# A change to a kernel

A Trainium2 kernel in raw Bass. Each change is traced through the code before it is run; then its result is given, and at the end why.

## The inputs

From the reference program:

~~~python
D_MODEL = 1024
BATCH = 1
SEQ = 256
DEPTH = 2
GRID_W = 64
NA_HEADS = 8
NA_HEAD_DIM = 64
NA_WIDTH = NA_HEADS * NA_HEAD_DIM
NA_WIN_R = 8
NA_WIN_C = 16
DA_HEADS = 4
DA_HEAD_DIM = 64
DA_V_DIM = 2 * DA_HEAD_DIM
DA_WIDTH = DA_HEADS * DA_V_DIM
MIX_WIDTH = NA_WIDTH + DA_WIDTH
IN_COLS = 4 * NA_WIDTH + 4 * DA_WIDTH
Q_BLOCK = 128
T5_BUCKETS = 32
T5_MAX_EXACT = 8
T5_MAX_DIST = 128
NORM_EPS = 1e-6
SUBLN_EPS = 1e-5
N_MEM = 256
N_MIXERS = 3
HEAD_DIM = 64
MIX_HEADS = 12
MIX_WIDTH_2 = MIX_HEADS * HEAD_DIM
XA_HEADS = 4
XA_WIDTH = XA_HEADS * HEAD_DIM
OUT_IN = MIX_WIDTH_2 + XA_WIDTH
ROPE_THETA = 500000.0
ROT_DIM = HEAD_DIM // 4
LN_EPS = 1e-5
RMS_EPS = 1e-6
DEEPNORM_ALPHA = (2.0 * DEPTH) ** 0.25
DEEPNORM_BETA = (8.0 * DEPTH) ** -0.25
NSA_KV_HEADS = 4
NSA_GROUP = MIX_HEADS // NSA_KV_HEADS
NSA_KV_WIDTH = NSA_KV_HEADS * HEAD_DIM
CMP_LEN = 32
CMP_STRIDE = 16
CMP_HIDDEN = 128
SEL_BLOCK = 64
SEL_TOPK = 16
WINDOW = 512
NSA_QBLOCK = 32
MLA_Q_RANK = 256
MLA_V = 64
def setup_inputs(seed=0):
    out = dict(first_inputs(seed))
    for name, value in second_inputs(seed + 1).items():
        if name != "x":
            out[name + "_2"] = value
    return out
def setup_inputs(seed=0):
    import zlib
    import numpy as np
    out = dict(_drawn_inputs(seed))
    spreads = {}
    factors = {'norm_g': 3.612,
     'na_rpb': 4.175,
     'subln_g': 8.0,
     'final_g': 4.54,
     'nsa_cmp_pe_2': 5.167,
     'mla_q_norm_2': 8.0,
     'mla_kv_norm_2': 8.0,
     'moe_b_grp_2': 7.693,
     'moe_b_exp_2': 6.194}
    for name, (base, spread) in spreads.items():
        noise = np.random.default_rng([zlib.crc32(name.encode()), seed]).standard_normal(out[name].shape)
        drawn = base * np.exp(spread * noise) if base else spread * noise
        out[name] = __import__('jax').numpy.asarray(drawn.astype(out[name].dtype))
    for name, factor in factors.items():
        out[name] = (out[name] * factor).astype(out[name].dtype)
    return out
~~~

## The kernel

This version passes the check below. Parts that the changes do not touch are left out, as marked.

~~~python
import math
from contextlib import ExitStack
import concourse.bass as bass
import numpy as np
from concourse import mybir
F32 = mybir.dt.float32
F32R = mybir.dt.float32r
I32 = mybir.dt.int32
ALU = mybir.AluOpType
ACT = mybir.ActivationFunctionType
AX = mybir.AxisListType
P = 128
S = 256
D = 1024
NC = D // P
NEG = -1.0e30
LOW = -3.0e38
DEPTH = 2
# ... lines 19 to 23 left out
GROUP = {what: group for group, names in (
    ("clear", "rw_clear kc_clear ec_clear vb_clear kr_clear"),
    ("rope", "rope_q rope_kc rope_kr rope_qM"),
# ... lines 27 to 33 stand in the diff
        self.new, self.sems, self.level, self.at, self.counting = new, {}, {}, {}, True
    def sem(self, name):
# ... lines 36 to 38 left out
    def after(self, what, key=None):
        if self.counting:
            return self.at.get((what, key), (None, 0))
        return self.at[what, key]
# ... lines 43 to 56 left out
    def up(self, *events, by=1):
        name = f"{GROUP.get(events[0][0], events[0][0])}_{self.name}"
        n = self.signals.level[name] = self.signals.level.get(name, 0) + by
        for what, key in events:
            self.signals.at[what, key] = (name, n)
        return self.signals.sem(name), by
    def step(self):
        return self.up(("step", None))
    def own(self):
        return f"step_{self.name}", self.signals.level.get(f"step_{self.name}", 0)
    def wait_ge(self, name, value):
        if name is not None and self.seen.get(name, 0) < value:
            self.seen[name] = value
            self.op.wait_ge(self.signals.sem(name), value)
class Psum:
    def __init__(self, banks, signals):
        self.banks, self.signals, self.of = banks, signals, {}
# ... lines 74 to 76 left out
    def take(self, ring, key):
        i = self.next.get(ring, 0)
        self.next[ring] = i + 1
        return self.put(ring[i % len(ring)], key)
    def put(self, bank, key):
        room = (None, 0)
# ... lines 83 to 86 left out
    def tile(self, key):
        return self.of[key] if key in self.of else self.banks[0]
def build_program(nc, T, out):
    with ExitStack() as ctx:
        def sb(name, shape, dt=F32):
# ... lines 92 to 95 left out
        after = sig.after
        psum = Psum([whole(ctx.enter_context(nc.psum_tensor(f"ps{i}", [P, 512], F32))) for i in range(8)], sig)
        take, tile = psum.take, psum.tile
        A, TR, O = (0, 1, 2, 3), (4, 5), (6, 7)
        shared = [("hT", [P, NC, S]), ("xn", [P, 2, D]), ("vy", [P, 4, D]), ("qk", [P, 16, S]), ("nat", [P, 3072])] + \
                 [(f"e{i}", [P, 2, S]) for i in range(4)] + [(f"p{i}", [P, 2, S]) for i in range(2)] + [(f"w{n}{i}", [P, 2048]) for i in range(NPAIR) for n in ("hi", "lo")]
        with ExitStack() as first:
            rounded = {n: whole(first.enter_context(nc.sbuf_tensor(n + "_r", shape, F32R))) for n, shape in shared}
        plain = {n: whole(sb(n, shape)) for n, shape in shared}
        hT, xn, vy, qk, nat = (plain[n] for n in ("hT", "xn", "vy", "qk", "nat"))
        hT_r, xn_r, vy_r, qk_r, nat_r = (rounded[n] for n in ("hT", "xn", "vy", "qk", "nat"))
        vv, y, y_r = vy[:, 0:2, :], vy[:, 2:4, :], vy_r[:, 2:4, :]
        x, sg, gb = whole(sb("x", [P, 2, D])), whole(sb("sg", [P, 2, D])), whole(sb("gb", [P, 2, D]))
        v5, mkT, mv = whole(sb("v5", [P, 4, 384])), whole(sb("mkT", [P, 2, 2, S])), whole(sb("mv", [P, 2, 2, S]))
        small, st = whole(sb("small", [P, 1024])), whole(sb("st", [P, 1536]))
        ident, caus = whole(sb("ident", [P, P])), whole(sb("caus", [P, S]))
        sbz = [whole(sb(f"sb{i}", [P, 2, S])) for i in range(3)]
# ... lines 113 to 123 left out
        def stat(n):
            cols["st"] += n
            assert cols["st"] <= 1536
            return st[:, cols["st"] - n:cols["st"]]
        def keep(n):
            cols["small"] += n
            assert cols["small"] <= 1024
            return small[:, cols["small"] - n:cols["small"]]
# ... lines 132 to 137 stand in the diff
        def w_unit(key, pieces, n, chunks, split=True, wide=False, at=None, room=()):
            U[key] = len(units)
# ... lines 140 to 146 left out
        def by_rows(key, src, c0, n, wide=False):
# ... lines 148 to 156 left out
        def by_cols(key, src, c0, n, split=True):
# ... lines 158 to 273 left out
        def pair_view(u):
            unit = units[u]
            return [m[:, 0:unit["chunks"] * unit["n"]].rearrange("p (c n) -> p c n", n=unit["n"]) for m in pairs[unit["pair"]]]
        def split_hi(e, u):
            unit = units[u]
            n = unit["chunks"] * unit["n"]
            for ev in unit["pair_room"]:
                e.wait_ge(*after(*ev))
            e.wait_ge(*after("landed", u))
            hi, w = pairs[unit["pair"]][0][:, 0:n], slots[unit["slot"]][:, 0:n]
            if e.name == "pool":
                e.op.tensor_scalar(hi, w, 1.0, None, ALU.mult).then_inc(*e.up(("w_hi", u)))
            else:
                e.op.activation(hi, w, ACT.Copy).then_inc(*e.up(("w_hi", u)))
        def split_lo(e, u):
            unit = units[u]
            n = unit["chunks"] * unit["n"]
            hi, lo = (m[:, 0:n] for m in pairs[unit["pair"]])
            e.wait_ge(*after("w_hi", u))
            e.op.tensor_tensor(lo, slots[unit["slot"]][:, 0:n], hi.bitcast(F32), ALU.subtract).then_inc(
                *e.up(("w_lo", u), ("taken", u)))
# ... lines 295 to 301 left out
        def pe_turn(e, tag, src, part, ready):
            e.wait_ge(*ready)
            for c2 in range(4 * part, 4 * part + 4, 2):
                ps, room = take(TR, (tag, "turn", c2))
                e.wait_ge(*room)
                for i in range(2):
                    for t in range(2):
                        tr = e.op.transpose(ps[:, (2 * i + t) * P:(2 * i + t + 1) * P], src[:, t, (c2 + i) * P:(c2 + i + 1) * P], ident)
                tr.then_inc(*e.up(("mm", (tag, "turn", c2))))
        def act_turn(e, tag, part, gain=None):
            for c2 in range(4 * part, 4 * part + 4, 2):
                ps = tile((tag, "turn", c2))
                e.wait_ge(*after("mm", (tag, "turn", c2)))
                if gain is None:
                    e.op.activation(hT_r[:, c2:c2 + 2, :], ps.rearrange("p (c s) -> p c s", c=2), ACT.Copy).then_inc(*e.up(("x_hi", (tag, c2))))
                    continue
                for c in (c2, c2 + 1):
                    e.op.activation(hT_r[:, c, :], ps[:, (c - c2) * S:(c - c2 + 1) * S], ACT.Copy, scale=gain[:, c:c + 1]).then_inc(
                        *e.up(("x_hi", (tag, c2))))
        def dve_turn(e, tag, lo, part, gain=None):
            lo4 = lo.rearrange("p t (c s) -> p c t s", s=P)
            for c2 in range(4 * part, 4 * part + 4, 2):
                ps = tile((tag, "turn", c2))
                e.wait_ge(*after("x_hi", (tag, c2)))
                done = (("x_lo", (tag, c2)), ("free", (tag, "turn", c2)))
                if gain is None:
                    e.op.tensor_tensor(lo4[:, c2:c2 + 2], ps.rearrange("p (c t s) -> p c t s", c=2, t=2),
                                       hT_r[:, c2:c2 + 2, :].bitcast(F32).rearrange("p c (t s) -> p c t s", t=2),
                                       ALU.subtract).then_inc(*e.up(*done))
                    continue
                for c in (c2, c2 + 1):
                    e.op.scalar_tensor_tensor(
                        out=lo4[:, c], in0=ps[:, (c - c2) * S:(c - c2 + 1) * S].rearrange("p (t s) -> p t s", t=2),
                        scalar=gain[:, c:c + 1], in1=hT_r[:, c, :].bitcast(F32).rearrange("p (t s) -> p t s", t=2),
                        op0=ALU.mult, op1=ALU.subtract).then_inc(*e.up(*done))
        def hi_of(c, t=None):
# ... lines 338 to 344 stand in the diff
                u = U[key + (i,)] if parts > 1 else U[key]
                hi_w, lo_w = pair_view(u)
                if before:
                    before(i)
                e.wait_ge(*after("w_lo", u))
                for t in range(2):
                    if i == 0:
                        bank[t], room = take(A, (tag, t))
                        e.wait_ge(*room)
                    ops = [p for k in range(nch) for c in (nch * i + k,) for p in
                           ((hi_of(c, t), hi_w[:, k, :]), (hi_of(c, t), lo_w[:, k, :]), (lo_of(lo, c, t), hi_w[:, k, :]))]
# ... lines 356 to 361 stand in the diff
                hi_w, lo_w = pair_view(u)
                ps, room = take(A, (tag, i))
                e.wait_ge(*room)
                e.wait_ge(*after("w_lo", u))
                for m in range(2):
                    cs = slice(m * P, (m + 1) * P)
                    pe_group(e, ps[:, m * S:(m + 1) * S],
                             [p for c in range(NC) for p in
                              ((hi_w[:, c, cs], hi_of(c)), (hi_w[:, c, cs], lo_of(lo, c)), (lo_w[:, c, cs], hi_of(c)))],
                             ("mm", (tag, i)), ("used", u))
        def evac(e, out_ap, in_ap, event, key, scale=None):
            e.wait_ge(*after("mm", key))
            if e.name == "act":
                return e.op.activation(out_ap, in_ap, ACT.Copy, scale=1.0 if scale is None else scale).then_inc(*e.up(event, ("free", key)))
            if scale is None:
                return e.op.tensor_copy(out_ap, in_ap).then_inc(*e.up(event, ("free", key)))
            return e.op.tensor_scalar(out_ap, in_ap, scale, None, ALU.mult).then_inc(*e.up(event, ("free", key)))
        def pool_rsqrt(e, out_ap, in_ap, mul, eps, ready, event):
            e.wait_ge(*ready)
            n = in_ap.shape[1]
            e.op.tensor_scalar(out_ap, in_ap, mul, eps, ALU.mult, ALU.add).then_inc(*e.step())
            e.wait_ge(*after("mhalf"))
            e.wait_ge(*e.own())
            return e.op.tensor_tensor(out_ap, out_ap, mhalf[:, 0:n], ALU.pow).then_inc(*e.up(event))
        def pool_pow(e, out_ap, in_ap, ready, event):
            e.wait_ge(*ready)
# ... lines 388 to 401 stand in the diff
                                      op0=ALU.add, op1=ALU.add).then_inc(*e.up(("ssum", tag)))
        def pool_x_rstd(e, tag):
            pool_pow(e, rms[tag]["rstd"], rms[tag]["both"], after("ssum", tag), ("rstd", tag))
# ... lines 405 to 438 left out
        def pe_scores(e, jobs):
            banks = []
# ... lines 441 to 478 left out
                                     stop=(kc == 1 and j["final"]), tile_position=(0, o))
# ... lines 480 to 516 left out
        def act_exponentials(e, jobs):
            for j, p, x in part_list(jobs):
                key = (j["tag"], j["s"], x)
                e.wait_ge(*after("z", key))
                E = j["tiles"][p]
# ... lines 522 to 621 left out
                        e.op.scalar_tensor_tensor(out=y[:, t, c], in0=ps[:, t, :], scalar=j["rstd"][:, t:t + 1], in1=sg[:, t, c],
                                                  op0=ALU.mult, op1=ALU.mult).then_inc(*e.up(("y_rows", j["tag"]), ("free", key)))
# ... lines 624 to 644 left out
                        e.op.tensor_tensor(j["rstd"], j["rstd"], j["r"][0], ALU.mult).then_inc(*e.up(("o_rstd", (j["tag"], j["s"]))))
# ... lines 646 to 675 left out
        def first_jobs(l):
            tag, jobs = ("f", l), []
            accs = [dict(c=c, gate=sg[:, c // 2, 256 * (c % 2):256 * (c % 2) + 256]) for c in range(4)]
            for h in range(8):
                o, c = 64 * (h % 2), h // 2
                jobs.append(dict(
                    parts=[(lambda t, o=o, c=c: qk[o:o + 64, c, t * P:(t + 1) * P], qk[o:o + 64, 4 + c, :])],
                    bias=lambda t, h=h: na_bias[:, h, 2 - 2 * t:6 - 2 * t, :].rearrange("p m k -> p (m k)"),
                    causal=False, v=lambda kc, h=h: vv[:, kc, 64 * h:64 * h + 64], acc=accs[c], o=o, gate=None,
                    ready=[("proj", (tag, 0, w)) for w in ("act", "dve")], bias_ready=[("na_bias", l)]))
            for h in range(4):
                jobs.append(dict(
                    parts=[(lambda t, s=s, h=h: qk[64 * s:64 * s + 64, 8 + h, t * P:(t + 1) * P],
# ... lines 689 to 691 left out
                    ready=[("proj", (tag, 1, w)) for w in ("act", "dve")], bias_ready=[("v5", None)]))
            return plan(tag, [g for c in range(4) for g in ([jobs[8 + c]], jobs[2 * c:2 * c + 2])], gb[:, 1, :])
        JOBS = {("f", l): first_jobs(l) for l in range(DEPTH)}
        def x_ready(l):
# ... lines 696 to 709 stand in the diff
                    pe_cols(e, (tag, "g", a), ("g", l, a), xn_r, 2)
                if a == 0 and l == 0:
                    e.wait_ge(*after("t5"))
                    for h in range(4):
                        ps, room = take(A, ("u5", h))
                        e.wait_ge(*room)
# ... lines 716 to 723 stand in the diff
                if late and i:
                    for c2 in range(4, 8, 2):
                        e.wait_ge(*after("x_lo", ((tag, "y"), c2)))
                else:
# ... lines 728 to 762 stand in the diff
                    for m in range(DEPTH):
                        e.wait_ge(*after("lam_d", m))
                        e.op.activation(lam[m]["e2"], lam[m]["d2"], ACT.Exp).then_inc(*e.up(("lam_e", m)))
                    for h in (0, 2):
                        evac(e, u5[:, 512 * h:512 * h + 512], tile(("u5", h)), ("u5", h), ("u5", h), scale=-1.0)
# ... lines 768 to 778 stand in the diff
            uo = U["out", l, 0, 0]
            split_hi(e, uo + 2)
# ... lines 781 to 806 stand in the diff
                        li = 0.8 - 0.6 * math.exp(-0.3 * m)
# ... lines 808 to 816 left out
                    for h in (1, 3):
                        evac(e, u5[:, 512 * h:512 * h + 512], tile(("u5", h)), ("u5", h), ("u5", h), scale=-1.0)
# ... lines 819 to 829 stand in the diff
            dve_attention(e, JOBS[tag])
            dve_turn(e, (tag, "y"), y_r, 1)
# ... lines 832 to 834 left out
            for half in range(2):
                c = slice(512 * half, 512 * half + 512)
                for t in range(2):
# ... lines 838 to 847 stand in the diff
                for m in range(DEPTH):
                    li = 0.8 - 0.6 * math.exp(-0.3 * m)
                    e.op.tensor_scalar(sub[:, 128 * m:128 * m + 128], sub[:, 128 * m:128 * m + 128], 1.0 - li, None, ALU.mult).then_inc(
# ... lines 851 to 853 left out
                e.op.dma_start(scr, u5).then_inc(*e.up(("u5_out", None), by=16))
                e.wait_ge(*after("u5_out"))
                e.op.dma_start(v5, bass.AP(scr.tensor, 127, [[2047, P], [512, 4], [1, 384]])).then_inc(*e.up(("v5", None), by=16))
# ... lines 857 to 859 left out
            for r in range(2):
                for h in range(8):
                    e.op.dma_start(na_bias[64 * r:64 * r + 64, h],
                                   bass.AP(rscr.tensor, ((l * 8 + h) * 7 + 1 - r) * 128 + 63,
                                           [[2 * 8 * 7 * 128 - 1, 64], [128, 6], [1, 64]])).then_inc(*e.up((f"na_raw{l}", None), by=16))
            e.wait_ge(*after("consts"))
            e.wait_ge(*after(f"na_raw{l}"))
            for h in range(8):
                e.op.tensor_tensor(na_bias[:, h], nam.unsqueeze(1).broadcast_to([P, 6, 64]), na_bias[:, h], ALU.subtract).then_inc(
# ... lines 869 to 871 left out
            for t in range(2):
                gv = sg[:, t, 512:1024].rearrange("p (h d) -> p h d", h=4)
                e.op.tensor_tensor(gv, gv, sub[:, 128 * l:128 * l + 128].unsqueeze(1).broadcast_to([P, 4, 128]), ALU.mult).then_inc(
                    *e.up(("gain", tag)))
            split_both(e, U["out", l, 0, 0])
# ... lines 877 to 898 stand in the diff
        def rope(e, t, view, heads, half, f0, tmp, trig_t, rows, event, to=None):
            sn = trig[0:rows, trig_t, 0, f0:f0 + half].unsqueeze(1).broadcast_to([rows, heads, half])
            cs = trig[0:rows, trig_t, 1, f0:f0 + half].unsqueeze(1).broadcast_to([rows, heads, half])
# ... lines 902 to 904 left out
            for o, i0, i1 in ((0, a, cs), (1, b, sn), (2, a, sn), (3, b, cs)):
                e.op.tensor_tensor(tm[o], i0, i1, ALU.mult).then_inc(*e.step())
# ... lines 907 to 942 left out
        def cross_jobs(l, ready):
            accs = [dict(c=c, gate=None) for c in (6, 7)]
            jobs = [dict(parts=[(lambda t, o=64 * (h % 2), c=h // 2: xqT[o:o + 64, c, t * P:(t + 1) * P], mkT[64 * (h % 2):64 * (h % 2) + 64, l, h // 2, :])],
                         bias=None, causal=False, v=lambda kc, h=h: mv[:, l, kc, 64 * h:64 * h + 64], acc=accs[h // 2], o=64 * (h % 2), gate=None,
                         ready=ready, bias_ready=[]) for h in range(4)]
# ... lines 948 to 950 left out
        xqT = v5.rearrange("p h m -> p (h m)")[:, 0:512].rearrange("p (c s) -> p c s", c=2)
        QN = nat[:, 0:2560].rearrange("p (t n) -> p t n", t=2)
        kc = qk[:, 10:16, :].rearrange("p a b -> p (a b)")[:, 0:5 * 272].rearrange("p (h s) -> p h s", h=5)
        gates = sg[:, 0, 700:772].rearrange("p (t n) -> p t n", t=2)
# ... lines 955 to 960 left out
        EC = xn[:, 1, 0:768].rearrange("p (t h n) -> p t h n", t=2, n=32)
# ... lines 962 to 972 left out
        def nsa_jobs():
            accs = [dict(c=c, gate=None, first=lambda e, ps, c=c: pe_compressed(e, ps, c)) for c in range(6)]
            ready = [("qT", i) for i in range(5)] + [("kvw", None)]
# ... lines 976 to 1012 left out
        def pe_flips(e, tag, src, dst_chunks, waits, taken=()):
            for c2 in range(0, dst_chunks, 2):
# ... lines 1015 to 1019 left out
                for i in range(min(2, dst_chunks - c2)):
                    for t in range(2):
# ... lines 1022 to 1035 stand in the diff
            for j in range(2):
                ps, room = take(A, ("cmp", j))
                e.wait_ge(*room)
                banks.append(ps)
            for i in range(2):
                e.wait_ge(*after("landed", U["cmp", i]))
                e.wait_ge(*after("kc", i))
# ... lines 1043 to 1076 left out
            banks = []
# ... lines 1078 to 1102 left out
        def act_mem(e, l, k):
            if k == "mk":
                evac(e, mkT[:, l], tile(("mk", l)).rearrange("p (c s) -> p c s", c=2), ("mk", l), ("mk", l))
            else:
                evac(e, mv[:, l, 0, :], tile(("mv", (l, 0)))[:, 0:S], ("mv", (l, 0)), ("mv", (l, 0)))
# ... lines 1108 to 1130 stand in the diff
                    for j in range(2):
                        e.wait_ge(*after("mm", ("cmp", j)))
                        e.op.activation(hb[:, j:j + 1], tile(("cmp", j))[:, 64:65], ACT.Copy).then_inc(*e.step())
                        e.wait_ge(*e.own())
                        e.op.activation(hid[:, 80 * j:80 * j + 64], tile(("cmp", j))[:, 0:64], ACT.Silu, bias=hb[:, j:j + 1]).then_inc(
# ... lines 1136 to 1138 left out
            for k in range(2):
# ... lines 1140 to 1142 left out
                else:
                    split_hi(e, U["ngate",])
                    split_hi(e, U["xq", 0, 0])
# ... lines 1146 to 1154 stand in the diff
                    e.wait_ge(*after("vb_clear"))
                    for i in range(4):
                        o = tile("vb")[32 * i:32 * i + 15, 0:192].rearrange("p (c d) -> p c d", c=3)
                        inst = e.op.activation(vb[32 * i:32 * i + 15, :, 64 * i:64 * i + 64], o, ACT.Copy)
                    inst.then_inc(*e.up(("vb", None), ("free", "vb")))
# ... lines 1160 to 1167 stand in the diff
            for c2 in (2, 6):
                evac(e, memT[:, c2:c2 + 2, :], tile(("memT", c2)).rearrange("p (c s) -> p c s", c=2), ("memT", c2), ("memT", c2))
# ... lines 1170 to 1179 left out
        def act_out(e, n):
            u = U["out", n, 0, 0]
# ... lines 1182 to 1200 stand in the diff
            rope(e, 0, kcn[0:15, :].rearrange("p (h d) -> p h d", h=4), 4, 8, 0, rope_room(sg[:, 1, 512:1024], 0, 32), 2, 15, ("rope_kc", None))
            split_lo(e, U["nkv", 1, 1])
            split_lo(e, U["ngate",])
            split_lo(e, U["xq", 0, 0])
# ... lines 1205 to 1210 stand in the diff
            mx, sm = ([m[:, 12 * t:12 * t + 12] for t in range(2)] for m in (cmx, csm))
            e.wait_ge(*after("ec_clear"))
            for g2 in range(2):
# ... lines 1214 to 1218 left out
                for t in range(2):
                    for G in range(2):
                        inst = e.op.tensor_tensor(EC[:, t, 6 * G + g2:6 * G + g2 + 5:2, 0:15],
# ... lines 1222 to 1269 left out
        norm = {(l, j): dict(mv=stat(4), var=stat(2), rstd=stat(2), bs=bn[l] if j == 0 else [stat(12) for _ in range(2)]) for l in range(DEPTH) for j in range(2)}
# ... lines 1271 to 1286 left out
                    e.op.scalar_tensor_tensor(out=x[:, t, c], in0=src[:, t, c], scalar=n["rstd"][:, t:t + 1], in1=gb[:, 1, c],
                                              op0=ALU.mult, op1=ALU.add).then_inc(*e.up(("x2", (tag, h))))
# ... lines 1289 to 1327 left out
            def turned(i):
                for c2 in range(4 * i, 4 * i + 4, 2):
                    e.wait_ge(*after("x_lo", ("mla", c2)))
# ... lines 1331 to 1395 left out
            evac(e, xqT, tile((("xq", 1), 0)).rearrange("p (c s) -> p c s", c=2), ("xqT", 1), (("xq", 1), 0), scale=0.125)
# ... lines 1397 to 1476 left out
        W = tail[:, 616:1024]
        used = {"W": 0}
# ... lines 1479 to 1490 left out
        part, beats = sbz2[:, 0:256], sbz2[:, 256:416].rearrange("p (s j i) -> p s j i", j=4, i=4)
# ... lines 1492 to 1678 left out
            evac(e, part, tile((tag, "part"))[:, 0:S], ("part", l), (tag, "part"))
# ... lines 1680 to 1760 left out
            e.op.tensor_reduce(most, tile(key)[:, 32:48], AX.X, ALU.max).then_inc(*e.up(("step", None), ("free", key)))
# ... lines 1762 to 1950 left out
            overflow(e, 1, n, pe_over)
# ... lines 1952 to 1957 stand in the diff
                act_first(e, l)
            e.wait_ge(*after("gain", ("f", 1)))
            e.op.dma_start(gb[:, 0, :], T["final_g"].partition_broadcast(P)).then_inc(*e.up(("final_g", None), by=16))
            act_final(e)
            act_nsa(e)
# ... lines 1963 to 1969 left out
        def act_router(e, l):
            if l == 0:
                e.wait_ge(*after("rw_clear"))
            for dst, src in ((rw[:, :, 0:4], T["moe_w_grp_2"][l].rearrange("(c p) n -> p c n", p=P)),
# ... lines 1974 to 1977 left out
                e.op.dma_start(dst, src).then_inc(*e.up((f"router{l}", None), by=16))
        def vector_program(e):
# ... lines 1980 to 1988 left out
            overflow(e, 1, n, dve_over)
# ... lines 1990 to 1995 stand in the diff
            e.op.memset(kc, 0.0).then_inc(*e.up(("kc_clear", None)))
# ... lines 1997 to 2003 left out
        def sync_program(e):
            for h in range(2):
                c = slice(512 * h, 512 * h + 512)
                e.op.dma_start(x[:, :, c], T["x"][0].rearrange("(t p) d -> p t d", p=P)[:, :, c]).then_inc(*e.up((f"x_in{h}", None), ("x_in", h), by=16))
# ... lines 2008 to 2028 left out
        def fetch(e, u0, u1, values_of=None):
# ... lines 2030 to 2072 left out
    lo = np.clip(col - 8, 0, 48)[:, None]
# ... lines 2074 to 2118 left out
~~~

## The check

Each version is built for the chip and then run in the instruction-level simulator with its race detector on. The run must end, and the outputs must be finite and agree with the reference within bounds. A version can fail by a data race, a semaphore race, a deadlock, NaN or inf, wrong values, a read of memory that it has not written, or a refusal by the build. The simulator fills memory that was never written with NaN and refuses most reads of bytes that still belong to an earlier tile.

## Change 1, to the kernel above

~~~diff
--- before.py
+++ after.py
@@ -27,7 +27,7 @@
     ("nsa", "q_rows kc kvw gates xqT memT mk mv qT kcn kcT vb hid mem_read ec_diff ec_exp EC pcT trig angles"),
     ("mla", "cn cn_q cn_kv c_sq c_rstd cT kr krT kr_all QM qM kM vM"),
     ("lam", "lam_d lam_e lam u5"),
-    ("norm", "ssq ssum rstd ln_rstd moments centred"),
+    ("norm", "ssq ssum rstd ln_rstd moments centred rB rstd_diag g_scaled"),
     ("route", "ge_diff ge_exp comb sel16 count Sel SelG")) for what in names.split()}
 class Signals:
     def __init__(self, new):
@@ -132,6 +132,7 @@
         mhalf, nam, cmadd, cmone, ng, inv = keep(24), keep(64), keep(32), keep(32), keep(16), keep(24)
         lamv, t5, posf, qg = keep(512), keep(4), keep(3), keep(3)
         lam_junk = [keep(64) for _ in range(2)]
+        one, fg = keep(1), keep(8)
         warm = stat(1)
         sub = gb[:, 0, 0:256]
         units, U = [], {}
@@ -338,7 +339,7 @@
             return hT_r[:, c, :] if t is None else hT_r[:, c, t * P:(t + 1) * P]
         def lo_of(lo, c, t=None):
             return lo[:, :, c * P:(c + 1) * P] if t is None else lo[:, t, c * P:(c + 1) * P]
-        def pe_rows(e, tag, key, lo, n, parts=2, before=None):
+        def pe_rows(e, tag, key, lo, n, parts=2, before=None, amid=None):
             nch = NC // parts
             bank = {}
             for i in range(parts):
@@ -356,6 +357,8 @@
                     for k, (a, b) in enumerate(ops):
                         mm = e.op.matmul(bank[t][:, 0:n], a, b, start=(i == 0 and k == 0), stop=(i == parts - 1 and k == len(ops) - 1))
                     mm.then_inc(*e.up(("mm", (tag, t)), ("used", u)))
+                    if amid and i + t == 0:
+                        amid()
         def pe_cols(e, tag, key, lo, count):
             for i in range(count):
                 u = U[key + (i,)]
@@ -388,14 +391,35 @@
             e.wait_ge(*after("mhalf"))
             e.op.tensor_tensor(out_ap, in_ap, mhalf[:, 0:in_ap.shape[1]], ALU.pow).then_inc(*e.up(event))
         rms = {t: dict(ssq=stat(4), both=stat(2), rstd=stat(2)) for t in (0, 1, "final")}
-        def act_x_squares(e, tag, ready):
-            for h in range(2):
-                e.wait_ge(*ready[h])
-                for t in range(2):
-                    e.wait_ge(*e.own())
-                    inst = e.op.activation(sbz[2].rearrange("p a b -> p (a b)"), x[:, t, 512 * h:512 * h + 512], ACT.Square,
-                                           scale=1.0 / math.sqrt(D), accum_out=rms[tag]["ssq"][:, 2 * h + t:2 * h + t + 1])
-                    inst.then_inc(*(e.step() if h + t < 2 else e.up(("ssq", tag))))
+        rows_B, diag_rstd = sbz[0][:, 0, :], sbz[1][:, 0, :].rearrange("p (t q) -> p t q", t=2)
+        rq = stat(2)
+        def dve_rstd_diag(e, tag):
+            e.wait_ge(*after("ident"))
+            e.wait_ge(*after("rstd", tag))
+            for t in range(2):
+                e.op.tensor_scalar(diag_rstd[:, t, :], ident, rms[tag]["rstd"][:, t:t + 1], None, ALU.mult).then_inc(*e.up(("rstd_diag", tag)))
+        def pe_rstd_row(e, tag):
+            ps, room = take(TR, (tag, "rB"))
+            e.wait_ge(*room)
+            e.wait_ge(*after("one"))
+            e.wait_ge(*after("rstd_diag", tag))
+            for t in range(2):
+                mm = e.op.matmul(ps[:, t * P:(t + 1) * P], one.broadcast_to([P, P]), diag_rstd[:, t, :], start=True, stop=True)
+            mm.then_inc(*e.up(("mm", (tag, "rB"))))
+        def act_rstd_row(e, tag):
+            evac(e, rows_B, tile((tag, "rB"))[:, 0:S], ("rB", tag), (tag, "rB"))
+        def dve_cols(e, out_ap, in_ap, scale, events):
+            n = in_ap.shape[1] // S
+            row = rows_B.unsqueeze(1).broadcast_to([P, n, S]) if n > 1 else rows_B
+            in_ap = in_ap.rearrange("p (c s) -> p c s", c=n) if n > 1 else in_ap
+            e.op.scalar_tensor_tensor(out=out_ap, in0=in_ap, scalar=scale, in1=row, op0=ALU.mult, op1=ALU.mult).then_inc(*e.up(*events))
+        def act_x_squares(e, tag, h, ready):
+            e.wait_ge(*ready)
+            for t in range(2):
+                e.wait_ge(*e.own())
+                inst = e.op.activation(sbz[2].rearrange("p a b -> p (a b)"), x[:, t, 512 * h:512 * h + 512], ACT.Square,
+                                       scale=1.0 / math.sqrt(D), accum_out=rms[tag]["ssq"][:, 2 * h + t:2 * h + t + 1])
+                inst.then_inc(*e.up(("ssq", tag), ("step", None)))
         def dve_x_sum(e, tag):
             e.wait_ge(*after("ssq", tag))
             e.op.scalar_tensor_tensor(out=rms[tag]["both"], in0=rms[tag]["ssq"][:, 0:2], scalar=1e-6, in1=rms[tag]["ssq"][:, 2:4],
@@ -696,14 +720,18 @@
             return [after("x_in", h) if l == 0 else after("x_res", (l - 1, h)) for h in range(2)]
         def pe_first(e, l):
             tag = ("f", l)
-            e.wait_ge(*after("ident"))
-            for part in range(2):
-                pe_turn(e, tag, xn, part, after("xn", (tag, part)))
+            if l == 0:
+                e.wait_ge(*after("ident"))
+                pe_turn(e, tag, x, 0, x_ready(0)[0])
             def turned(i):
                 for c2 in range(4 * i, 4 * i + 4, 2):
                     e.wait_ge(*after("x_lo", (tag, c2)))
             for a in range(2):
-                pe_rows(e, (tag, "v", a), ("v", l, a), xn_r, 512, before=None if a else turned)
+                if a:
+                    pe_rows(e, (tag, "v", a), ("v", l, a), xn_r, 512)
+                else:
+                    pe_rows(e, (tag, "v", a), ("v", l, a), xn_r, 512, before=turned, amid=lambda: pe_turn(e, tag, x, 1, x_ready(l)[1]))
+                    pe_rstd_row(e, l)
                 if a:
                     pe_rows(e, (tag, "g", a), ("g", l, a), xn_r, 512)
                 else:
@@ -716,8 +744,10 @@
                         pe_group(e, ps, [(t5[0:32, h:h + 1].broadcast_to([32, P]), oneh[0:32, :])], ("mm", ("u5", h)))
                 pe_cols(e, (tag, "qk", a), ("qk", l, a), xn_r, 4)
             pe_attention(e, JOBS[tag])
-            pe_out(e, l, ("f", l), lambda i: pe_turn(e, (tag, "y"), y, 1, after("y_rows", tag)) if i else None, late=True)
-        def pe_out(e, n, tag, turn, late):
+            after_this = "nsa" if l else ("f", l + 1)
+            pe_out(e, l, ("f", l), lambda i: pe_turn(e, (tag, "y"), y, 1, after("y_rows", tag)) if i else None, late=True,
+                   ahead=lambda: pe_turn(e, after_this, x, 0, x_ready(l + 1)[0]))
+        def pe_out(e, n, tag, turn, late, ahead=None):
             def ready(i):
                 if late:
                     turn(i)
@@ -728,35 +758,45 @@
                     for c in range(4 * i, 4 * i + 4):
                         e.wait_ge(*after("y_lo", (tag, c)))
             for half in range(2):
-                pe_rows(e, (tag, "out", half), ("out", n, half), y_r, 512, before=None if half else ready)
+                pe_rows(e, (tag, "out", half), ("out", n, half), y_r, 512, before=(lambda i: ahead() if i and ahead else None) if half else ready)
         def act_first(e, l):
             tag = ("f", l)
-            act_x_squares(e, l, x_ready(l))
             u0 = U["v", l, 0, 0]
-            split_hi(e, u0)
-            split_hi(e, u0 + 1)
             if l == 0:
                 e.wait_ge(*after("ident"))
+                act_turn(e, tag, 0, gain=ng[:, 0:8])
+                split_hi(e, u0)
+                act_turn(e, tag, 1, gain=ng[:, 0:8])
+                split_hi(e, u0 + 1)
+                for h in range(2):
+                    act_x_squares(e, l, h, x_ready(l)[h])
             else:
+                act_x_squares(e, l, 0, x_ready(l)[0])
+                split_hi(e, u0)
+                e.wait_ge(*after("used", U["out", l - 1, 1, 0]))
+                act_turn(e, tag, 0, gain=ng[:, 8 * l:8 * l + 8])
+                split_hi(e, u0 + 1)
+                act_x_squares(e, l, 1, x_ready(l)[1])
                 e.wait_ge(*after("mm", ((("f", l - 1), "out", 1), 1)))
-            for part in range(2):
-                act_turn(e, tag, part, gain=ng[:, 8 * l:8 * l + 8])
+                act_turn(e, tag, 1, gain=ng[:, 8 * l:8 * l + 8])
+            act_rstd_row(e, l)
             for a in range(2):
                 uv, ug, uq = U["v", l, a, 0], U["g", l, a, 0], U["qk", l, a, 0]
                 split_hi(e, uv + 2)
                 split_hi(e, uv + 3)
-                evac(e, vv[:, 0, 512 * a:512 * a + 512], tile(((tag, "v", a), 0)), ("proj", (tag, a, "act")), ((tag, "v", a), 0))
+                e.wait_ge(*after("rstd", l))
+                evac(e, vv[:, 0, 512 * a:512 * a + 512], tile(((tag, "v", a), 0)), ("proj", (tag, a, "act")), ((tag, "v", a), 0),
+                     scale=rms[l]["rstd"][:, 0:1])
                 for i in range(2):
                     split_hi(e, ug + i + 2)
                     if not a:
-                        key = ((tag, "g", a), i)
-                        e.wait_ge(*after("mm", key))
-                        e.op.activation(sg[:, i, 0:512], tile(key), ACT.Silu).then_inc(*e.up(("proj", (tag, a, "act")), ("free", key)))
+                        e.wait_ge(*after("g_scaled", (tag, i)))
+                        e.op.activation(sg[:, i, 0:512], sg[:, i, 0:512], ACT.Silu).then_inc(*e.up(("proj", (tag, a, "act"))))
                 if a:
                     for t in range(2):
                         key = ((tag, "g", a), t)
                         e.wait_ge(*after("mm", key))
-                        e.op.activation(sg[:, t, 512:1024], tile(key), ACT.Silu).then_inc(
+                        e.op.activation(sg[:, t, 512:1024], tile(key), ACT.Silu, scale=rms[l]["rstd"][:, t:t + 1]).then_inc(
                             *e.up(("proj", (tag, a, "act")), ("silu", tag), ("free", key)))
                     e.op.activation(warm, mhalf[:, 0:1], ACT.Exp).then_inc(*e.step())
                 if a == 0 and l == 0:
@@ -768,11 +808,6 @@
                 for i in range(4):
                     if not (a and i >= 2):
                         split_hi(e, uq + i + 2)
-                    if i % 2 == 0:
-                        key = ((tag, "qk", a), i)
-                        c = 8 * a + 2 * i
-                        evac(e, qk[:, c:c + 2, :], tile(key).rearrange("p (c s) -> p c s", c=2), ("proj", (tag, a, "act")), key,
-                             scale=-0.125 if i < 2 else None)
             e.wait_ge(*after("mm", ((tag, "qk", 1), 3)))
             act_attention(e, JOBS[tag])
             act_turn(e, (tag, "y"), 1)
@@ -781,26 +816,26 @@
             split_hi(e, uo + 3)
         def dve_first(e, l):
             tag = ("f", l)
-            dve_x_sum(e, l)
-            e.wait_ge(*after("rstd", l))
-            if l:
-                e.wait_ge(*after("mm", (((("f", l - 1), "qk", 1), 3))))
-            for h in range(2):
-                c = slice(512 * h, 512 * h + 512)
-                for t in range(2):
-                    e.op.tensor_scalar(xn[:, t, c], x[:, t, c], rms[l]["rstd"][:, t:t + 1], None, ALU.mult).then_inc(*e.up(("xn", (tag, h))))
-            u0 = U["v", l, 0, 0]
-            split_lo(e, u0)
-            e.wait_ge(*after("ident"))
-            for part in range(2):
-                dve_turn(e, tag, xn_r, part, gain=ng[:, 8 * l:8 * l + 8])
+            if l == 0:
+                e.wait_ge(*after("ident"))
+                dve_turn(e, tag, xn_r, 0, gain=ng[:, 0:8])
+                split_lo(e, U["v", 0, 0, 0])
+                dve_turn(e, tag, xn_r, 1, gain=ng[:, 0:8])
+                dve_x_sum(e, l)
+            dve_rstd_diag(e, l)
             for a in range(2):
                 uv, ug, uq = U["v", l, a, 0], U["g", l, a, 0], U["qk", l, a, 0]
                 split_lo(e, uv + 2)
                 split_lo(e, uv + 3)
-                evac(e, vv[:, 1, 512 * a:512 * a + 512], tile(((tag, "v", a), 1)), ("proj", (tag, a, "dve")), ((tag, "v", a), 1))
+                evac(e, vv[:, 1, 512 * a:512 * a + 512], tile(((tag, "v", a), 1)), ("proj", (tag, a, "dve")), ((tag, "v", a), 1),
+                     scale=rms[l]["rstd"][:, 1:2])
                 for i in range(2):
                     split_lo(e, ug + i + 2)
+                    if not a:
+                        key = ((tag, "g", a), i)
+                        e.wait_ge(*after("mm", key))
+                        e.wait_ge(*after("rB", l))
+                        dve_cols(e, sg[:, i, 0:512].rearrange("p (c s) -> p c s", c=2), tile(key), 1.0, [("g_scaled", (tag, i)), ("free", key)])
                 if a == 0 and l == 0:
                     e.wait_ge(*after("lamv"))
                     for m in range(DEPTH):
@@ -819,11 +854,10 @@
                 for i in range(4):
                     if not (a and i >= 2):
                         split_lo(e, uq + i + 2)
-                    if i % 2:
-                        key = ((tag, "qk", a), i)
-                        c = 8 * a + 2 * i
-                        evac(e, qk[:, c:c + 2, :], tile(key).rearrange("p (c s) -> p c s", c=2), ("proj", (tag, a, "dve")), key,
-                             scale=-0.125 if i < 2 else None)
+                    key = ((tag, "qk", a), i)
+                    e.wait_ge(*after("mm", key))
+                    dve_cols(e, qk[:, 8 * a + 2 * i:8 * a + 2 * i + 2, :], tile(key), -0.125 if i < 2 else 1.0,
+                             [("proj", (tag, a, "dve")), ("free", key)])
             if l == 0:
                 e.wait_ge(*after("u5_out"))
             e.wait_ge(*after("lam", l))
@@ -838,10 +872,15 @@
                     key = ((tag, "out", half), t)
                     e.wait_ge(*after("mm", key))
                     e.op.tensor_tensor(x[:, t, c], tile(key), x[:, t, c], ALU.add).then_inc(*e.up(("x_res", (l, half)), ("free", key)))
+                if half:
+                    dve_x_sum(e, "final" if l else l + 1)
+                else:
+                    split_lo(e, U["nkc", 0] if l else U["v", l + 1, 0, 0])
+                dve_turn(e, "nsa" if l else ("f", l + 1), xn_r, half, gain=fg if l else ng[:, 8 * l + 8:8 * l + 16])
         def pool_first(e, l):
             tag = ("f", l)
+            split_lo(e, U["v", l, 0, 1])
             pool_x_rstd(e, l)
-            split_lo(e, U["v", l, 0, 1])
             if l == 0:
                 e.op.dma_start(rscr, T["rpb_pad"].rearrange("l h m k -> (l h m k)").partition_broadcast(64)).then_inc(*e.up(("rscr", None), by=16))
                 e.wait_ge(*after("sub"))
@@ -877,22 +916,39 @@
             split_both(e, U["out", l, 0, 1])
             pool_attention(e, JOBS[tag])
         def act_final(e):
-            act_x_squares(e, "final", x_ready(2))
+            act_x_squares(e, "final", 0, x_ready(2)[0])
             split_hi(e, U["nkc", 0])
+            e.wait_ge(*after("used", U["out", 1, 1, 0]))
+            e.wait_ge(*after("fg"))
+            act_turn(e, "nsa", 0, gain=fg)
             split_hi(e, U["nkc", 1])
+            act_x_squares(e, "final", 1, x_ready(2)[1])
+            e.wait_ge(*after("mm", ((("f", 1), "out", 1), 1)))
+            act_turn(e, "nsa", 1, gain=fg)
+            act_rstd_row(e, "final")
         def dve_final(e):
-            dve_x_sum(e, "final")
-            e.wait_ge(*after("rstd", "final"))
+            dve_rstd_diag(e, "final")
+            e.op.tensor_scalar(rq, rms["final"]["rstd"], -0.125, None, ALU.mult).then_inc(*e.up(("rq", None)))
+            for i in range(2):
+                for m in range(2):
+                    key = ("nkc", i, m)
+                    e.wait_ge(*after("mm", key))
+                    e.wait_ge(*after("rB", "final"))
+                    e.wait_ge(*after("kc_clear"))
+                    dve_cols(e, kc[:, 2 * i + m, 0:S], tile(key)[:, 0:S], 1.0, [("kc", i), ("free", key)])
+            split_lo(e, U["nq", 0, 0])
+            split_lo(e, U["nq", 0, 1])
+        def dve_final_x(e):
             e.wait_ge(*after("final_g"))
+            e.wait_ge(*after("mm", ("nsa", "turn", 6)))
             for h in range(2):
                 c = slice(512 * h, 512 * h + 512)
                 for t in range(2):
                     e.op.scalar_tensor_tensor(out=x[:, t, c], in0=x[:, t, c], scalar=rms["final"]["rstd"][:, t:t + 1], in1=gb[:, 0, c],
                                               op0=ALU.mult, op1=ALU.mult).then_inc(*e.up(("x2", ("start", h))))
-            split_lo(e, U["nkc", 0])
         def pool_final(e):
+            split_lo(e, U["nkc", 1])
             pool_x_rstd(e, "final")
-            split_lo(e, U["nkc", 1])
         trig = stat(144).rearrange("p (t f i) -> p t f i", t=3, f=2)
         def rope_room(m, t, n):
             return [m[:, (4 * t + i) * n:(4 * t + i + 1) * n] for i in range(4)]
@@ -1022,14 +1078,28 @@
                         tr = e.op.transpose(ps[:, (2 * i + t) * P:(2 * i + t + 1) * P], src[:, t, (c2 + i) * P:(c2 + i + 1) * P], ident)
                 tr.then_inc(*e.up(("mm", key), *[("taken", u) for u in taken]))
         def pe_nsa(e):
-            for part in range(2):
-                pe_turn(e, "nsa", x, part, after("x2", ("start", part)))
-            def turned(i):
-                for c2 in range(4 * i, 4 * i + 4, 2):
+            banks = {}
+            for half in range(2):
+                for c2 in range(4 * half, 4 * half + 4, 2):
                     e.wait_ge(*after("x_lo", ("nsa", c2)))
-            turned(0)
-            turned(1)
-            pe_cols(e, "nkc", ("nkc",), xn_r, 2)
+                for i in range(2):
+                    u = U["nkc", i]
+                    hi_w, lo_w = pair_view(u)
+                    e.wait_ge(*after("w_lo", u))
+                    for m in range(2):
+                        key, cs = ("nkc", i, m), slice(m * P, (m + 1) * P)
+                        if half == 0:
+                            banks[key], room = take(A, key)
+                            e.wait_ge(*room)
+                        ops = [p for c in range(4 * half, 4 * half + 4) for p in
+                               ((hi_w[:, c, cs], hi_of(c)), (hi_w[:, c, cs], lo_of(xn_r, c)), (lo_w[:, c, cs], hi_of(c)))]
+                        for k, (p, q) in enumerate(ops):
+                            mm = e.op.matmul(banks[key][:, 0:S], p, q, start=(half + k == 0), stop=(half == 1 and k == len(ops) - 1))
+                        if half:
+                            mm.then_inc(*e.up(("mm", key), ("used", u)))
+                    if half + i == 0:
+                        pe_turn(e, "nsa", x, 1, x_ready(2)[1])
+            pe_rstd_row(e, "final")
             pe_rows(e, ("nq", 0), ("nq", 0), xn_r, 384)
             w1 = [slots[units[U["cmp", i]]["slot"]].rearrange("p (c n) -> p c n", n=P) for i in range(2)]
             banks = []
@@ -1108,23 +1178,19 @@
         def dve_mem_values(e, l):
             evac(e, mv[:, l, 1, :], tile(("mv", (l, 1)))[:, 0:S], ("mv", (l, 1)), ("mv", (l, 1)))
         def act_nsa(e):
-            e.wait_ge(*after("mm", ((("f", 1), "out", 1), 1)))
-            for part in range(2):
-                act_turn(e, "nsa", part)
             split_hi(e, U["nq", 0, 0])
             e.wait_ge(*after("kc_clear"))
             for j in range(2):
                 e.op.dma_start(kc[64 * j:64 * j + 64, 4, 0:32], T["cmp_peT"][j]).then_inc(*e.up(("cmp_pe", None), by=16))
             e.op.dma_start(w2, T["nsa_cmp_w2_2"][0].rearrange("j n d -> n j d")).then_inc(*e.up(("w2", None), by=16))
-            e.wait_ge(*after("kc_clear"))
-            evac(e, kc[:, 0:2, 0:S], tile(("nkc", 0)).rearrange("p (c s) -> p c s", c=2), ("kc", 0), ("nkc", 0))
             split_hi(e, U["nq", 0, 1])
             for G in range(2):
                 for i in range(2):
                     split_hi(e, U["nkv", 0, i] if G else U["nq", 1, i])
                 key = (("nq", G), 0)
+                e.wait_ge(*after("rq"))
                 evac(e, QN[:, 0, 384 * G:384 * G + 384].rearrange("p (i g d) -> p g i d", i=3, g=2),
-                     tile(key)[:, 0:384].rearrange("p (g i d) -> p g i d", g=2, i=3), ("q_rows", 0), key, scale=-0.125)
+                     tile(key)[:, 0:384].rearrange("p (g i d) -> p g i d", g=2, i=3), ("q_rows", 0), key, scale=rq[:, 0:1])
                 if G == 0:
                     act_load_norm(e, 0, 0, after("x2", ("start", 1)))
                     act_angles(e)
@@ -1146,9 +1212,10 @@
                 for t in range(2):
                     key = (("nkv", k), t)
                     e.wait_ge(*after("mm", key))
-                    e.op.activation(QN[:, t, 768 + 256 * k:1024 + 256 * k], tile(key)[:, 0:256], ACT.Copy).then_inc(*e.up(("q_rows", 0)))
+                    e.op.activation(QN[:, t, 768 + 256 * k:1024 + 256 * k], tile(key)[:, 0:256], ACT.Copy, scale=rms["final"]["rstd"][:, t:t + 1]).then_inc(
+                        *e.up(("q_rows", 0)))
                     e.wait_ge(*after("taken", U["cmp", 0]))
-                    e.op.activation(vv[:, t, 256 * k:256 * k + 256], tile(key)[:, 256:512], ACT.Copy).then_inc(
+                    e.op.activation(vv[:, t, 256 * k:256 * k + 256], tile(key)[:, 256:512], ACT.Copy, scale=rms["final"]["rstd"][:, t:t + 1]).then_inc(
                         *e.up(("q_rows", 0), ("kvw", None), ("free", key)))
                 if k == 0:
                     e.wait_ge(*after("mm", "vb"))
@@ -1160,8 +1227,8 @@
                     evac(e, kcT[:, :, 0:15], tile("kcT")[:, 0:32].rearrange("p (c n) -> p c n", c=2)[:, :, 0:15], ("kcT", None), "kcT")
             for t in range(2):
                 e.wait_ge(*after("mm", ("ngate", t)))
-                e.op.activation(gates[:, t, :], tile(("ngate", t))[:, 0:36], ACT.Sigmoid).then_inc(*e.up(("gates", None), ("free", ("ngate", t))))
-            evac(e, xqT, tile((("xq", 0), 0)).rearrange("p (c s) -> p c s", c=2), ("xqT", 0), (("xq", 0), 0), scale=0.125)
+                e.op.activation(gates[:, t, :], tile(("ngate", t))[:, 0:36], ACT.Sigmoid, scale=rms["final"]["rstd"][:, t:t + 1]).then_inc(
+                    *e.up(("gates", None), ("free", ("ngate", t))))
             for c2 in (0, 4, 8):
                 evac(e, qk[:, c2:c2 + 2, :], tile(("qT", c2)).rearrange("p (c s) -> p c s", c=2), ("qT", c2 // 2), ("qT", c2))
             e.op.activation(warm, mhalf[:, 0:1], ACT.Exp).then_inc(*e.step())
@@ -1182,19 +1249,16 @@
             split_hi(e, u + 2)
             split_hi(e, u + 3)
         def dve_nsa(e):
-            for part in range(2):
-                dve_turn(e, "nsa", xn_r, part)
-            split_lo(e, U["nq", 0, 0])
-            split_lo(e, U["nq", 0, 1])
-            e.wait_ge(*after("kc_clear"))
-            evac(e, kc[:, 2:4, 0:S], tile(("nkc", 1)).rearrange("p (c s) -> p c s", c=2), ("kc", 1), ("nkc", 1))
             dve_angles(e)
             for G in range(2):
                 for i in range(2):
                     split_lo(e, U["nkv", 0, i] if G else U["nq", 1, i])
                 key = (("nq", G), 1)
+                e.wait_ge(*after("rq"))
                 evac(e, QN[:, 1, 384 * G:384 * G + 384].rearrange("p (i g d) -> p g i d", i=3, g=2),
-                     tile(key)[:, 0:384].rearrange("p (g i d) -> p g i d", g=2, i=3), ("q_rows", 1), key, scale=-0.125)
+                     tile(key)[:, 0:384].rearrange("p (g i d) -> p g i d", g=2, i=3), ("q_rows", 1), key, scale=rq[:, 1:2])
+                if G == 0:
+                    dve_final_x(e)
             split_lo(e, U["nkv", 1, 0])
             e.wait_ge(*after("kcn"))
             e.wait_ge(*after("trig"))
@@ -1205,6 +1269,9 @@
             e.wait_ge(*after("q_rows", 0))
             e.wait_ge(*after("q_rows", 1))
             rope(e, 0, QN[:, 0, :].rearrange("p (h d) -> p h d", d=64), 20, 8, 0, q_room[0], 0, P, ("rope_q", 0))
+            key = (("xq", 0), 0)
+            e.wait_ge(*after("mm", key))
+            dve_cols(e, xqT, tile(key), 0.125, [("xqT", 0), ("free", key)])
             for c2 in (2, 6):
                 evac(e, qk[:, c2:c2 + 2, :], tile(("qT", c2)).rearrange("p (c s) -> p c s", c=2), ("qT", c2 // 2), ("qT", c2))
             am, om = cmadd.rearrange("p (t n) -> p t n", t=2), cmone.rearrange("p (t n) -> p t n", t=2)
@@ -1952,6 +2019,7 @@
         def scalar_program(e):
             for dst, src in ((ident, T["c_ident"]), (ng, T["norm_gT"])):
                 e.op.dma_start(dst, src).then_inc(*e.up(("ident", None), by=16))
+            e.op.dma_start(fg, T["final_g"].rearrange("(c p) -> p c", p=P)).then_inc(*e.up(("fg", None), by=16))
             e.op.dma_start(pos_i, T["posT"]).then_inc(*e.up(("pos", None), by=16))
             e.op.dma_start(qg, T["mla_gT"]).then_inc(*e.up(("qg", None), by=16))
             for l in range(DEPTH):
@@ -1990,6 +2058,7 @@
             dve_norm(e, 1, 1, z)
         def gpsimd_program(e):
             e.op.memset(mhalf, -0.5).then_inc(*e.up(("mhalf", None)))
+            e.op.memset(one, 1.0).then_inc(*e.up(("one", None)))
             for l in range(DEPTH):
                 pool_first(e, l)
             e.wait_ge(*after("mm", (("f", 1), "av", 7)))
~~~

### Trace

1. Hunks in order.
 - GROUP "norm" gains rB, rstd_diag and g_scaled.
 - `one, fg = keep(1), keep(8)` come from `small`.
 - `pe_rows` gets `amid`, called after the first bank's first part.
 - New helpers use `rows_B` (sbz[0][:,0,:]), `diag_rstd` (sbz[1][:,0,:]) and `rq`. `act_x_squares` is rewritten to take one half, still with sbz[2] as its output.
 - `pe_first` and `pe_out` transpose raw x, with `ahead` in the out projection.
 - `act_first` and `dve_first` apply rstd at evacuation. All qk evacuations move to the vector engine.
 - `act_final` takes over ACT's nsa turn and `dve_final` the kc writes. `dve_final_x` is split off.
 - `pe_nsa` accumulates nkc in four A banks.
 - `act_nsa` and `dve_nsa` scale by rq or rstd. xqT moves to the vector engine.
 - New fg DMA and `one` memset.

2. Names. Does each new operand have a writer before its first read? `one` is memset on gpsimd and PE has `e.wait_ge(*after("one"))`. `fg` comes by DMA and ACT has `e.wait_ge(*after("fg"))`. The vector engine reads fg in `dve_turn` only after x_hi from that ACT turn, so it is ordered behind it. `rq` is written on the vector engine, and both readers wait `after("rq")`. The visible `keep` calls now total 192+522+128+9 = 851 of 1024, and an assert guards the total.

3. Legality of the rstd row. `one.broadcast_to([P, P])` as stationary against the diagonal of rstd gives out[m, q] = rstd[q] in every partition: 128 columns per t, 256 in all, within one bank. Both operands are F32. `dve_cols` has one PSUM input and one SBUF input, so the Trainium skill's PSUM page limit of one PSUM tensor input holds.

4. Turn of layer l+1 during the out projection. hT_r still holds transposed y; may ACT overwrite chunks 0-3? Half 1, part 0 reads them last, and `after("used", U["out", l - 1, 1, 0])` has the level of the t=1 increment. Chunks 4-7 wait for mm of (out, 1), 1. xn_r was last read by the qk matmuls, and y comes after those, so this is covered.

5. Deadlock, layer 1. PE: out half 1 part 0, `ahead` (needs x_res half 0), part 1, then v part 0, `amid` (needs x_res half 1). Vector: add half 0, split_lo of v 0, turn 0 (needs x_hi), add half 1, x_sum (needs four squares), turn 1. ACT: squares 0, split_hi, turn 0, split_hi, squares 1 (needs x_res half 1), turn 1. Pool: split_lo of v 1, then rstd. The `ahead` turn takes the two TR banks that y's chunks 4 and 6 used, and part 1 needs those chunks anyway. The rB bank needs only the turn-1 release. No cycle appears in the printed waits; the pair room is in left-out lines.

6. Deadlock, layer 0. ACT does split_hi of v 0 before turn 1, and turn 1 needs `amid`, which follows v part 0's t=0 matmuls. Those need w_lo of v 0, which the vector engine issues before its own turn 1. The chain advances.

7. `act_x_squares`, the rewritten lines:
 `e.wait_ge(*e.own())`, then an activation into all of `sbz[2]`, then `inst.then_inc(*e.up(("ssq", tag), ("step", None)))`.
 Which semaphore does that raise? In `up`: `name = f"{GROUP.get(events[0][0], events[0][0])}_{self.name}"`. The first event is "ssq", so the name is `norm_act`. The "step" event only gets a record in `at`.
 And what does `own` wait for? `return f"step_{self.name}", self.signals.level.get(f"step_{self.name}", 0)`: the level of `step_act`, which these increments never raise.

8. By hand for h=0 of layer 0, with step_act at level L.
 - t=0: own is (step_act, L); the square of x[:,0,0:512] goes to sbz[2]; norm_act goes to n+1.
 - t=1: own is again (step_act, L), and `self.seen.get(name, 0) < value` is false, so no wait is issued. The square of x[:,1,0:512] goes to the same 512 columns of sbz[2]; norm_act goes to n+2.
 - h=1: t=0 and t=1 behave the same way, up to n+4. In layer 0 the second call follows at once and waits only on x_in.
 So consecutive activations overwrite one buffer with no wait between them.
 The removed version used `e.step() if h + t < 2 else e.up(("ssq", tag))`: the first three squares (h+t = 0, 1, 1) raised step_act, and each next `own` covered the one before. That order is now gone. Elsewhere in the printed lines step comes first, as in `e.up(("step", None), ("free", key))`.

9. Does something else order the two writes? Between them on ACT there is only the `own` call, which emits nothing. Issue order is the queue's order; the Trainium skill's PSUM page calls ScalarE's queue strict FIFO, but the Vector page warns that same-engine order without a semaphore does not make a read-after-write between consecutive instructions safe, and this kernel waits on itself before reusing a buffer. The values do not suffer, since sbz[2] is junk and `accum_out` goes to four separate columns, and `dve_x_sum` waits for the fourth norm_act level. The harm is two unordered writes to the same bytes, which the race detector is there to report.

10. Remaining places.
 - rows_B and diag_rstd of layer 1: rstd needs squares issued after ACT's layer-0 attention, so the earlier sbz readers on ACT are behind.
 - Attention of layer 0 can reuse sbz[0] only after proj events that follow the rows_B reads on the vector engine.
 - In-place Silu on sg waits g_scaled.
 - kc writes wait kc_clear.
 - `dve_final_x` waits for turn 6, and the squares lie behind rstd.
 - nkc: start only on half 0's first matmul in its own bank, stop on half 1's last.
 - rows_B must survive until xqT; the nsa scratch layout is left out and is not judged.

11. Forecast. The fault met first is the pair of squares into sbz[2], in layer 0, on every schedule: the mislabelled increment leaves `own` empty. The doubt is whether the detector counts write-after-write on one in-order engine; the passing code's careful step there suggests it does. Everything else printed closes. A data race is expected.

Verdict before the run: it fails with a data race (chance of passing: 22 in 100).

### Result

The version was refused by the build.

~~~text
ValueError: Your last dimension for in_final_g ap.ap=[[1, 128], [128, 8]] isn't contiguous! This results in O(n) DMAs for 1 element each. Fix or silence with `dma_start(..., allow_slow_non_contiguous=True)` or `with nc.allow_non_contiguous_dma(reason=...)`, which add [1, 1] padding
  line 2185, in kernel: build_program(nc, args, out)
  line 2120, in build_program: @block.scalar
  line 2122, in _: scalar_program(Engine("act", e, sig))
  line 2022, in scalar_program: e.op.dma_start(fg, T["final_g"].rearrange("(c p) -> p c", p=P)).then_inc(*e.up(("fg", None), by=16))
~~~

## Trying a fix

The build refuses the new load of `fg`. The view `rearrange("(c p) -> p c", p=P)` gives the source ap `[[1, 128], [128, 8]]`: 128 partitions at step 1, then a last dimension of 8 elements at step 128. Each element would need its own descriptor. The added DMA line in `scalar_program` set this off; `ng` comes from `norm_gT` instead. A repair that reads `final_g` contiguously must still put element 128*c + p into `fg[p, c]`. Eight rows of 128 and one transpose on the tensor engine do so, while `sbz[1]` waits for its first diagonal; silencing the message would keep the scattered read. The patch also mends the separate slip of steps 7 to 9: "step" must be the first event, so that `own` covers the previous square.

~~~diff
--- before.py
+++ after.py
@@ -394,4 +394,5 @@
         rows_B, diag_rstd = sbz[0][:, 0, :], sbz[1][:, 0, :].rearrange("p (t q) -> p t q", t=2)
         rq = stat(2)
+        fg_rows = sbz[1][0:8, 0, 0:P]
         def dve_rstd_diag(e, tag):
             e.wait_ge(*after("ident"))
@@ -420,5 +421,5 @@
                 inst = e.op.activation(sbz[2].rearrange("p a b -> p (a b)"), x[:, t, 512 * h:512 * h + 512], ACT.Square,
                                        scale=1.0 / math.sqrt(D), accum_out=rms[tag]["ssq"][:, 2 * h + t:2 * h + t + 1])
-                inst.then_inc(*e.up(("ssq", tag), ("step", None)))
+                inst.then_inc(*e.up(("step", None), ("ssq", tag)))
         def dve_x_sum(e, tag):
             e.wait_ge(*after("ssq", tag))
@@ -723,4 +724,7 @@
             if l == 0:
                 e.wait_ge(*after("ident"))
+                ps, room = psum.put(TR[0], "fg")
+                e.wait_ge(*room)
+                e.op.transpose(ps[:, 0:8], fg_rows, ident[0:8, 0:8]).then_inc(*e.up(("mm", "fg")))
                 pe_turn(e, tag, x, 0, x_ready(0)[0])
             def turned(i):
@@ -765,4 +769,5 @@
             if l == 0:
                 e.wait_ge(*after("ident"))
+                evac(e, fg, tile("fg")[:, 0:8], ("fg", None), "fg")
                 act_turn(e, tag, 0, gain=ng[:, 0:8])
                 split_hi(e, u0)
@@ -2018,7 +2023,6 @@
             overflow(e, 1, n, pe_over)
         def scalar_program(e):
-            for dst, src in ((ident, T["c_ident"]), (ng, T["norm_gT"])):
+            for dst, src in ((ident, T["c_ident"]), (ng, T["norm_gT"]), (fg_rows, T["final_g"].rearrange("(c p) -> c p", p=P))):
                 e.op.dma_start(dst, src).then_inc(*e.up(("ident", None), by=16))
-            e.op.dma_start(fg, T["final_g"].rearrange("(c p) -> p c", p=P)).then_inc(*e.up(("fg", None), by=16))
             e.op.dma_start(pos_i, T["posT"]).then_inc(*e.up(("pos", None), by=16))
             e.op.dma_start(qg, T["mla_gT"]).then_inc(*e.up(("qg", None), by=16))
~~~

The source is now eight contiguous rows, so the refusal should go. The `ident` wait covers all three loads, and the first turn waits for the release of `fg`'s bank. The diagonal overwrites the rows only after `rstd`, which lies behind the transpose. No space is added. The risks are a left-out early user of `sbz[1]`, the left-out body of `put`, and an ordering fault elsewhere in this large change that the refusal hid. Chance of passing: 57 in 100.

The patched version passed the check.

The run confirms that the patched version builds, ends and passes the check; it was not run on a chip. The patch cures the refusal: `final_g` is read in contiguous rows and `fg` keeps its values. It adds order: layer 0's first turn on PE and ACT now stands behind the `fg` transpose and its evacuation. The swapped events in `act_x_squares` were not tested alone, so no run proves that hunk necessary.

## Why change 1 failed

In a raw Bass kernel like this one, the builder refuses a DRAM source whose last dimension is strided, unless the call or a surrounding block permits it. The rule comes from the message and is one of cost: the Trainium skill's page on DMA says that a strided last dimension lowers to one descriptor per element. In the printed lines before the change, `final_g` was loaded only through `partition_broadcast(P)`, whose rows are contiguous, and `ng` from `norm_gT`.

On a chip. The build refuses this version, so no program exists and nothing reaches a chip.

The trace in hindsight. Step 2 closed `fg` by asking who writes it and when, never what shape the transfer has. Step 3 tested operands for legality, but only those of the rstd row and of `dve_cols`. The neighbouring loads `T["norm_gT"]` and `T["mla_gT"]`, whose names suggest stored transposes, were a hint.

The missing wait of steps 7 to 9 was read correctly from `up` and `own`. The patched version restores it by naming "step" first, so both events are recorded at a level of `step_act` and the next `own` covers the previous square. Whether the detector would have reported the two writes is unknown: no version that builds was run without that wait. Step 11 ranked that fault as the first met, although a build refusal precedes any run. Its "Everything else printed closes" overlooked the `fg` load.

To carry over. When a change adds a `dma_start` with a rearranged or strided DRAM source, write out its [step, count] pairs and check that the last dimension is contiguous, or that the call or a surrounding block carries the builder's explicit permission.
